# A change to a kernel

A Trainium2 kernel in raw Bass. Each change is traced through the code before it is run; then its result is given, and at the end why.

## The inputs

From the reference program:

~~~python
D_MODEL = 1024
BATCH = 1
SEQ = 256
DEPTH = 2
GRID_W = 64
CTX_LEN = 256
HEAD_DIM = 64
ATTN_WIDTH = D_MODEL // 2
N_Q_HEADS = ATTN_WIDTH // HEAD_DIM
N_KV_HEADS = N_Q_HEADS // 4
GQA_GROUP = N_Q_HEADS // N_KV_HEADS
KV_WIDTH = N_KV_HEADS * HEAD_DIM
POOL_WINDOWS = (2, 4, 8, 16)
N_POOL_GROUPS = len(POOL_WINDOWS)
POOL_WIDTH = D_MODEL // 4
POOL_GROUP = POOL_WIDTH // N_POOL_GROUPS
N_FOURIER_GROUPS = 4
FOURIER_WIDTH = D_MODEL // 4
FOURIER_GROUP = FOURIER_WIDTH // N_FOURIER_GROUPS
MIX_WIDTH = ATTN_WIDTH + POOL_WIDTH + FOURIER_WIDTH
Q_END = ATTN_WIDTH
K_END = Q_END + KV_WIDTH
KV_END = K_END + KV_WIDTH
POOL_END = KV_END + POOL_WIDTH
IN_WIDTH = POOL_END + FOURIER_WIDTH
D_FF = -(-8 * D_MODEL // (3 * 256)) * 256
Q_BLOCK = 128
ROPE_THETA = 10000.0
EPS = 1e-6
DEPTH_2 = 1
D_MIX = D_MODEL
D_ATT = D_MIX // 2
ATT_HEAD_DIM = 64
ATT_HEADS = D_ATT // ATT_HEAD_DIM
D_MLSTM = D_MIX - D_ATT
MLSTM_HEADS = 4
MLSTM_HEAD_DIM = D_MLSTM // MLSTM_HEADS
def setup_inputs(seed=0):
    out = dict(first_inputs(seed))
    for name, value in second_inputs(seed + 1).items():
        if name != "x":
            out[name + "_2"] = value
    return out
def setup_inputs(seed=0):
    import zlib
    import numpy as np
    out = dict(_drawn_inputs(seed))
    spreads = {}
    factors = {'b_ada': 2.732,
     'g_mix': 4.772,
     'g_ffn': 2.847,
     'q_gain': 8.0,
     'k_gain': 8.0,
     'pool_scale': 6.508,
     'b_ada_2': 3.596,
     'norm1_g_2': 8.0,
     'conv_b_2': 64.0,
     'attn_out_g_2': 8.0,
     'mlstm_out_g_2': 8.0,
     'norm2_g_2': 8.0,
     'b_rg_2': 8.0,
     'b_re_2': 34.337,
     'norm_f_g_2': 8.755}
    for name, (base, spread) in spreads.items():
        noise = np.random.default_rng([zlib.crc32(name.encode()), seed]).standard_normal(out[name].shape)
        drawn = base * np.exp(spread * noise) if base else spread * noise
        out[name] = jnp.asarray(drawn.astype(out[name].dtype))
    for name, factor in factors.items():
        out[name] = (out[name] * factor).astype(out[name].dtype)
    return out
~~~

## The kernel

This version passes the check below. Parts that the changes do not touch are left out, as marked.

~~~python
import numpy as np
import concourse.bass as bass
from concourse import mybir
F32 = mybir.dt.float32
F32R = mybir.dt.float32r
BF16 = mybir.dt.bfloat16
I32 = mybir.dt.int32
U32 = mybir.dt.uint32
ALU = mybir.AluOpType
ACT = mybir.ActivationFunctionType
AX = mybir.AxisListType
D = 1024
# ... lines 13 to 15 left out
HALF = 11
# ... lines 17 to 19 left out
BATCH = 8
# ... lines 21 to 24 left out
V_BADA, V_PS, V_QG, V_KG, V_BADA2 = 128, 224, 228, 230, 256
K_POOL, K_DFT, K_R1, K_D, K_RD, K_CD, K_SD = 0, 0, 1024, 1152, 1408, 1664, 1792
K_END = 1920
S_ID, S_BD, S_COS, S_SIN = 0, 128, 256, 512
# ... lines 29 to 91 left out
    half = np.arange(32, dtype=np.float32)
# ... lines 93 to 98 left out
KB = 1024
SCRATCH = 128
BASE = 128 + SCRATCH
SLOTS = 10
ON_PE = (0, 1, 2, 3, 4, 8)
TURNS = (0, 1, 2, 3, 5, 6, 7, 4, 8)
VECTORS_OF = {5: (0, 1), 6: (2,), 7: (2,)}
# ... lines 106 to 108 left out
        self.slot, self.landed, self.fill, self.used, self.after = slot, landed, fill, None, None
# ... lines 110 to 121 left out
        load.after, self.inside[k] = self.inside[k], load
# ... lines 123 to 125 left out
    def __init__(self, parts, n, N, pair=None):
        self.parts, self.n, self.N, self.out, self.pair, self.bank, self.after = parts, n, N, None, pair, None, None
def fm(ap, k):
    return ap.rearrange("p (k n) -> p k n", k=k)
def block_program(nc, A):
# ... lines 131 to 134 left out
    oX, oH, oG, oR, oZ, oS, oW = 0, 16 * KB, 48 * KB, 92 * KB, 156 * KB, 176 * KB, 176 * KB + 9888
# ... lines 136 to 139 left out
    GH = at("GH", [128, HALF, 512], F32R, oG)
    GL = at("GL", [128, HALF, 512], F32R, oG + 22 * KB)
    def slot_at(k):
        return oR + 8 * KB * k if k < 8 else oW + 22 * KB + 8 * KB * (k - 8)
    R = [at(f"R{i}", [128, 2048], F32, slot_at(i)) for i in range(SLOTS)]
# ... lines 145 to 147 left out
    KTr = at("KTr", [128, 512], F32, oZ + 8 * KB)
    Z = at("Z", [128, 4, 640], F32, oZ + 10 * KB)
    TMP = [at(f"TMP{i}", [128, 512], F32, oZ + 2 * KB * i) for i in range(8)]
    RES = at("RES", [128, S_END], F32, oS)
    ONES = at("ONES", [128, 128], F32, oS + 3072)
    VEC = at("VEC", [128, 304], F32, oS + 3584)
    MOD = at("MOD", [128, 3, 48, 3], F32, oS + 4800)
    SG = at("SG", [128, 8, 2], F32, oS + 6528)
    WPF = at("WPF", [128, 4, 128], F32, oS + 6816)
# ... lines 157 to 165 left out
    RSQ = at("RSQ", [128, 512], F32, oG + 22 * KB)
    RSK = at("RSK", [32, 512], F32, oG + 24 * KB)
    HPK = at("HPK", [128, 128], F32, oG + 26 * KB)
    HPR = at("HPR", [128, 2], F32, oG + 26 * KB + 512)
# ... lines 170 to 176 stand in the diff
    QKM = at("QKM", [128, 8, 259], F32, o2)
    QK2 = at("QK2", [128, 8, 256], F32, o2 + 8320)
    TWO = at("TWO", [128, B_END], F32, o2 + 16512)
    GI = at("GI", [4, 256], F32, o2 + 23712)
    GF = at("GF", [4, 256], F32, o2 + 24736)
    SEL = at("SEL", [4, 4, 128], F32, o2 + 25792)
# ... lines 183 to 187 left out
    VA = at("VA", [128, 2, 512], F32, oZ + 8 * KB)
# ... lines 189 to 230 left out
    SLOT = [at(f"SLOT{i}", [128, 2, 256], F32, oH + 16 * KB + 2 * KB * i) for i in range(2)]
# ... lines 232 to 234 left out
    HT = [at(f"HT{i}", [128, 4, 32], F32, oH + 26 * KB + 512 * i) for i in range(2)]
# ... lines 236 to 241 left out
    PS = [nc.alloc_psum_tensor(f"ps{i}", [128, 512], F32) for i in range(8)]
    ident = RES[:, S_ID:S_BD]
# ... lines 244 to 247 left out
    d_ring = [sem(f"d_ring{k}") for k in range(SLOTS)]
    d_cs, d_two2 = sem("d_cs"), sem("d_two2")
    d_res, d_vec, d_wp, d_two, d_wr, d_out = (sem(n) for n in ("d_res", "d_vec", "d_wp", "d_two", "d_wr", "d_out"))
    s_init, s_vt, s_xt, s_x0, s_sc = (sem(n) for n in ("s_init", "s_vt", "s_xt", "s_x0", "s_sc"))
    s_amm, s_at, s_atr, s_mod = (sem(n) for n in ("s_amm", "s_at", "s_atr", "s_mod"))
# ... lines 253 to 256 left out
    s_evi, s_ztr, s_z = (sem(n) for n in ("s_evi", "s_ztr", "s_z"))
    s_hsq, s_hnm, s_hln, s_hex, s_hnd, s_rp, s_rope = (
        sem(n) for n in ("s_hsq", "s_hnm", "s_hln", "s_hex", "s_hnd", "s_rp", "s_rope"))
    s_sco, s_max, s_ex, s_rcp, s_nrm, s_tn, s_pt, s_pv = (
        sem(n) for n in ("s_sco", "s_max", "s_ex", "s_rcp", "s_nrm", "s_tn", "s_pt", "s_pv"))
    s_ot, s_gh, s_gl, s_mx, s_dm = (sem(n) for n in ("s_ot", "s_gh", "s_gl", "s_mx", "s_dm"))
# ... lines 263 to 287 left out
        lo, hi = pair_rows(src)
# ... lines 289 to 294 left out
        return ring.plan(fill, parts=3)
    def const_load(name, n):
        return ring.plan(lambda e, k: e.dma_start(R[k][:, 0:n], A[name]).then_inc(d_ring[k], 16), hold=True)
    tiles, ada = [], []
# ... lines 299 to 328 left out
    def plan_tiles(src, cols, N, fill=0, each=8):
# ... lines 330 to 351 left out
    consts, first_of = [], {}
    for i in range(2):
        N = 512 if i == 0 else 256
# ... lines 355 to 377 left out
        for half in range(2):
# ... lines 379 to 397 left out
            for c in range(4):
                pair = [(down_load(A["w_down"][i], HALF * half + k0, kn, 256 * c), kn) for k0, kn in ((0, 6), (6, 5))]
# ... lines 400 to 425 left out
    N_IN2 = len(pieces)
# ... lines 427 to 442 left out
        for half in range(2):
# ... lines 444 to 456 left out
            copy_of[j] = len(copy_of)
            t.out = (s_evi, 20 + len(copy_of))
    ROWS2 = {j: q for q, j in enumerate(j for j, (name, m) in enumerate(pieces) if name in ("va", "v"))}
# ... lines 460 to 466 stand in the diff
            last_in2 = dict(last_in)
    def bank_of(t):
        return PS[tiles[t].bank]
# ... lines 470 to 489 left out
    def dve_start(e):
        e.memset(ONES[:, :], 1.0).then_inc(s_init, 1)
        e.memset(WPF[:, :, :], 0.0).then_inc(s_init, 1)
# ... lines 493 to 552 left out
    def dve_weigh(e, b, k):
        load, done = weighed[b, k]
        sums, vectors = weighed_sums(b), VECTORS_OF[b]
# ... lines 556 to 586 left out
    def act_ada(e, b):
        p = TURNS.index(b)
        e.wait_ge(s_amm, summed_up(b) if b in VECTORS_OF else multiplied(8 * ON_PE.index(b) + 7))
# ... lines 590 to 593 left out
        elif b == 3:
            e.wait_ge(s_mx, 20)
        e.activation(at_of(b)[:, :], PS[6][:, :], ACT.Copy).then_inc(s_at, 1)
    def pe_ada_turn(e, b):
        p = TURNS.index(b)
        e.wait_ge(s_at, p + 1)
        if p:
            e.wait_ge(s_mod, p)
            e.wait_ge(s_z, 1 if b == 1 else 10 if b in (4, 8) else 5)
        else:
            e.wait_ge(s_init, 6)
        for j in range(4):
            last = e.transpose(PS[7][:, 128 * j:128 * j + 128], at_of(b)[:, 128 * j:128 * j + 128], ident)
        last.then_inc(s_atr, 1)
    def dve_ada(e, b):
        which, c = b // 3, 16 * (b % 3)
        col = (V_BADA + 48 * which if which < 2 else V_BADA2) + c
        mod = MOD[:, which, c:c + 16, :].rearrange("p (g j) r -> p g j r", g=4)
        bias = VEC[:, col:col + 16].rearrange("p (g j) -> p g j", g=4).unsqueeze(3).to_broadcast([128, 4, 4, 3])
        e.wait_ge(s_atr, TURNS.index(b) + 1)
# ... lines 614 to 620 stand in the diff
            pe_ada_turn(e, TURNED_AT[a])
    def act_fill(e, a):
        if a % 8 == 7:
            act_ada(e, ON_PE[a // 8])
    def dve_fill(e, a):
        if a in TURNED_AT:
            dve_ada(e, TURNED_AT[a])
    STREAMS = (1, 2, 2, 1, 1)
# ... lines 629 to 647 left out
    def dve_square(e, n, k, N):
        if k % 2 if n else k >= 6:
            if n and k >= 4:
                e.wait_ge(s_acc, 5 * n + k - 8)
            lo = 256 if n and k == 7 and N == 512 else 0
# ... lines 653 to 684 left out
    def act_rstd(e, n, N, w):
        if n == 0:
            act_warm(e, w)
        parts = [stream(s) for s in range(STREAMS[n])] if n else [slice(0, N)]
# ... lines 689 to 776 left out
    IN_ROOMS = more_rooms("WI", oG + 22 * KB, oG + 30 * KB)
    GU_ROOMS = more_rooms("WG", oG + 14 * KB, oG + 36 * KB)
    IN2_ROOMS = more_rooms("WJ", oG + 8 * KB, oG + 16 * KB)
    fours = {first_of["in", 0]: IN_ROOMS, first_of["in", 1]: IN_ROOMS, first_of["gu", 0, 0]: GU_ROOMS,
             first_of["gu", 1, 0]: GU_ROOMS, first_of["in2"]: IN2_ROOMS}
# ... lines 782 to 786 left out
    room, x, users = {}, 0, [0, 0, 0]
    first_third, t2 = first_of["in2"] + 5, first_of["out2"]
    fours[t2] = OUT2_ROOMS
    for t in range(N_TILES):
        t0 = t - 2 if t - 2 in fours else t - 3 if t - 3 in fours else None
# ... lines 792 to 820 left out
    def dve_high(e, t):
# ... lines 822 to 825 left out
        load, col, K = tiles[t].parts[0]
        e.wait_ge(d_ring[load.slot], load.landed)
        w, H = views(t, 0, load, col, K, room[t][0])
        e.tensor_copy(H, w).then_inc(s_wd, 1)
    def act_split(e, t):
        if t == first_third:
            e.wait_ge(*third.after.used)
        if room[t][2]:
            e.wait_ge(s_mm, room[t][2])
        k0 = 0
        for load, col, K in tiles[t].parts:
            e.wait_ge(d_ring[load.slot], load.landed)
            w, H = views(t, k0, load, col, K, room[t][0])
            last = e.activation(H, w, ACT.Copy)
            k0 += K
        last.then_inc(s_wh, 1)
    def dve_split(e, t):
        e.wait_ge(*high[t])
        k0 = 0
        for load, col, K in tiles[t].parts:
            w, H = views(t, k0, load, col, K, room[t][0])
            L = views(t, k0, load, col, K, room[t][1])[1]
            last = e.tensor_tensor(L, w, H.bitcast(F32), ALU.subtract)
            k0 += K
        last.then_inc(s_wl, 1)
    narrow = {}
    def load_cols(load, K):
        return narrow.get(id(load), 256)
    for i in range(2):
        for half in range(2):
# ... lines 856 to 882 stand in the diff
                e.wait_ge(*bank_free[t0 + j])
            elif tiles[t0 + j].after is not None:
                e.wait_ge(*tiles[tiles[t0 + j].after].out)
        for k in range(8):
            ready(k)
            for j in range(4):
                if k == 0:
                    e.wait_ge(*high[t0 + j])
                b, N = bank_of(t0 + j), tiles[t0 + j].N
                e.matmul(b[:, 0:N], room[t0 + j][0][:, k, :], xh(k, N), start=(k == 0), stop=False)
                e.matmul(b[:, 0:N], room[t0 + j][0][:, k, :], xl(k, N), start=False, stop=False)
        for j in range(4):
            b, N = bank_of(t0 + j), tiles[t0 + j].N
            e.wait_ge(s_wl, t0 + j + 1)
# ... lines 897 to 905 stand in the diff
            elif j >= 4:
                pe_tile(e, t0 + j, xh, xl, None, None if mid is None else lambda: mid(j))
            if after is not None:
                after(j)
    def linear(split, e, t0, n, after=None, begun=0, then=None):
        for t in range(t0 + begun, t0 + 1):
            split(e, t)
        done = max(begun, 1)
# ... lines 914 to 928 left out
    def act_linear(e, t0, n, after=None, begun=0, then=None):
        linear(act_split, e, t0, n, after, begun, then)
    def dve_linear(e, t0, n, after=None, begun=0, then=None):
        linear(dve_split, e, t0, n, after, begun, then)
    hh = lambda k, N: HH[:, k, 0:N]
    hl = lambda k, N: HL[:, k, 0:N]
    gh = lambda k, N: GH[:, k, 0:N]
    gl = lambda k, N: GL[:, k, 0:N]
# ... lines 937 to 946 left out
    def act_in(e, i, j):
        t = first_of["in", i] + j
        N = tiles[t].N
# ... lines 950 to 952 left out
        elif j in ROW_OF:
# ... lines 954 to 959 left out
        e.activation(dst, bank_of(t)[:, 0:N], ACT.Copy).then_inc(s_evi, 1)
    def pe_rows(e, i, j):
        z, nt = ROW_OF[j], tiles[first_of["in", i] + j].N // 128
        e.wait_ge(s_evi, 10 * i + j + 1)
        e.wait_ge(s_mod, 7 if i else 1 if z == 0 else 2)
        if z:
            e.wait_ge(s_z, 5 * i + z)
        for a in range(nt):
            last = e.transpose(PS[7][:, 128 * a:128 * a + 128], ZT[z % 3][:, 128 * a:128 * a + 128], ident)
        last.then_inc(s_ztr, 1)
    def dve_rows(e, i, j):
        z, nt = ROW_OF[j], tiles[first_of["in", i] + j].N // 128
        e.wait_ge(s_ztr, 5 * i + z + 1)
        e.tensor_copy(Z[:, 0:nt, 128 * z:128 * z + 128], PS[7][:, 0:128 * nt].rearrange("p (a n) -> p a n", n=128))\
# ... lines 974 to 980 stand in the diff
        src, n = head_job(i, q)
        e.wait_ge(s_evi, 10 * i + (q + 2 if q else 1))
# ... lines 983 to 990 left out
    def act_head_root(e, i, queries):
        n = head_job(i, 1)[1] if queries else 512
        root, sums = (RSQ[:, 0:n], PS[4][:, 0:n]) if queries else (RSK[:, :], PS[5][0:32, :])
        c = 4 * i + 2 * queries
        e.wait_ge(s_hnm, 2 * i + 1 + queries)
        e.activation(root, sums, ACT.Ln, bias=EB[0:128 if queries else 32, 0:1], scale=1.0 / 64).then_inc(s_kq, 1)
        e.wait_ge(s_kq, c + 1)
        e.activation(root, root, ACT.Exp, scale=-0.5).then_inc(s_kq, 1)
    def dve_head_pick(e, i):
        e.wait_ge(s_mm, first_of["in", i] + 4)
        for h in range(2):
            e.tensor_reduce(HPR[:, h:h + 1], ident[:, 16 * h:128:32], AX.X, ALU.add).then_inc(s_hpk, 1)
# ... lines 1003 to 1026 left out
    def pe_turn_keys(e, i):
        kc = R[consts[i][1].slot]
# ... lines 1029 to 1031 left out
    def pe_turn_queries(e, i, h):
        kc = R[consts[i][1].slot]
# ... lines 1034 to 1095 left out
    def dve_in_end(e, i, j):
# ... lines 1097 to 1114 left out
            dve_rows(e, i, 8)
        for a in fills_of(i, j):
            dve_fill(e, a)
# ... lines 1118 to 1250 stand in the diff
        m, a, n = step2(s)
        if a == 0:
            e.wait_ge(s_rope, 30 + 6 * (m + 1))
        if s:
            e.wait_ge(s_ex, 48 + 2 * s)
# ... lines 1256 to 1260 left out
        for g in range(2):
            e.matmul(PS[4 + g][:, n - 128:n], ident, TWO[:, B_TRI + 128:B_TRI + 256], start=False, stop=True).then_inc(s_sco, 1)
    def dve_max2(e, s):
        n = step2(s)[2]
        for g in range(2):
            v = 48 + 2 * s + g
            e.wait_ge(s_sco, v + 1)
            e.tensor_reduce(stats(v)[:, 0:1], PS[4 + g][:, 0:n], AX.X, ALU.max, negate=True).then_inc(s_max, 1)
    def act_exp2(e, s):
        n = step2(s)[2]
        for g in range(2):
            v = 48 + 2 * s + g
            e.wait_ge(s_max, v + 1)
            if s >= 2:
                e.wait_ge(s_tn, v - 3)
# ... lines 1276 to 1304 left out
    def pe_values2(e, m):
# ... lines 1306 to 1311 left out
        for lo, hi, n in ((0, 128, 1), (128, 256, 2)):
            for j in range(n):
                for g in range(2):
                    c = 128 * m + 64 * g
                    mm = e.matmul(PS[7][64 * g:64 * g + 64, lo:hi], VA[:, j, c:c + 64], PT2[g][:, j, lo:hi], start=(j == 0),
# ... lines 1317 to 1341 left out
    def dve_norms_a(e):
        for m in range(4):
            e.wait_ge(s_hbc, 7 + m)
            e.scalar_tensor_tensor(AO[m], AO[m], VEC[:, V_AG + m:V_AG + m + 1], PS[SPREAD_BANK[m]][:, 0:256], ALU.mult, ALU.mult)                .then_inc(s_hnd, 1)
    def dve_out_copy(e, o, bank, scale=None):
        t = MU[o % 3]
        if o >= 3:
            e.wait_ge(s_gl, o - 2)
        if scale is None:
            e.tensor_copy(t[:, 0:256], bank[:, 0:256]).then_inc(s_ot, 1)
        else:
            e.tensor_scalar(t[:, 0:256], bank[:, 0:256], scale, None, ALU.mult).then_inc(s_ot, 1)
    def dve_out_low(e, o, m, lo):
        e.wait_ge(s_gh, o + 1)
        e.tensor_tensor(GL[:, m, lo:lo + 256], MU[o % 3][:, 0:256], GH[:, m, lo:lo + 256].bitcast(F32), ALU.subtract).then_inc(s_gl, 1)
    def dve_out(e, o, bank, m, lo, scale=None):
        dve_out_copy(e, o, bank, scale)
        dve_out_low(e, o, m, lo)
# ... lines 1360 to 1431 stand in the diff
        T = TMP[m % 7][:, 0:N]
        if j % 2 == 0:
            e.wait_ge(s_mm, t + 1)
            if m >= 7:
                e.wait_ge(s_fl, g - 6)
            e.activation(T, bank_of(t)[:, 0:N], ACT.Silu).then_inc(s_silu, 1)
        else:
            e.wait_ge(s_gu, g + 1)
            e.activation(GH[:, m, 0:N], T, ACT.Copy).then_inc(s_fh, 1)
    def dve_gu(e, i, half, j):
# ... lines 1442 to 1444 left out
        N, g = tiles[t].N, 11 * (2 * i + half) + m
# ... lines 1446 to 1448 left out
        e.tensor_tensor(T, bank_of(t)[:, 0:N], T, ALU.mult).then_inc(s_gu, 1)
# ... lines 1450 to 1453 left out
    def normed(n):
        def ready(k):
            return (s_hl, made(n, k, STREAMS[n] - 1))
# ... lines 1457 to 1463 stand in the diff
            return (s_fl, 11 * (2 * i + half) + k + 1)
# ... lines 1465 to 1477 stand in the diff
                for a in fills[0:1]:
                    pe_fill(e, a)
                if j == KT - 1:
                    pe_last_sum(e, n)
                for a in fills[1:]:
                    pe_fill(e, a)
            return after
        def first_sums(n):
            def inside(j):
                if j == KT - 1:
                    pe_sum(e, n, N)
            return inside
        def gu_after(half, j):
# ... lines 1491 to 1498 left out
            elif (half, j) == (1, 3):
                pe_ada_turn(e, 6)
            elif (half, j) == (1, 17):
                pe_weighed(e, 7)
            elif (half, j) == (1, 19):
                pe_ada_turn(e, 7)
# ... lines 1505 to 1512 stand in the diff
            pe_linear(e, first_of["down", i, half], 8, gh, gl, waiting(e, gated(i, half)),
                      sums(2 * i + 2, None) if half else down_after, first_sums(2 * i + 2) if half else None)
    def act_layer(e, i):
        N, ns = (512, 2) if i == 0 else (256, 1)
        t0 = first_of["in", i]
        if i:
            act_split(e, t0 + 1)
            act_rstd(e, 2, 512, 2)
            act_norm(e, 2, shift_of(1, 0))
        else:
            act_ada(e, 0)
# ... lines 1524 to 1531 stand in the diff
                    x_done(e, key, k, ns)
                act_square(e, n, k, N)
                if k == 6:
                    act_warm(e, n)
                elif k == 7 and N == 512:
                    e.wait_ge(s_xr, XR[key] + 15)
                    act_last_square(e, n)
            return add
# ... lines 1540 to 1542 left out
        def act_gu_end(half, j):
            act_gu(e, i, half, j)
            if i == 0 and (half, j) in ((0, 5), (1, 2), (1, 18)):
                act_ada(e, {(0, 5): 3, (1, 2): 6, (1, 18): 7}[half, j])
# ... lines 1547 to 1553 stand in the diff
        for half in range(2):
            act_linear(e, first_of["gu", i, half], 22, lambda j: act_gu_end(half, j), begun=1 if half else 4,
                       then=first_of["down", i, half])
            act_linear(e, first_of["down", i, half], 8, sums(2 * i + 2, ("down", i, 1)) if half else act_down_end,
                       begun=1, then=(first_of["in2"] if i else first_of["in", 1]) if half else first_of["gu", i, 1])
    def dve_layer(e, i):
        N, ns = (512, 2) if i == 0 else (256, 1)
        t0 = first_of["in", i]
        if i:
            dve_norm(e, 2, both_scales(2, 1, 8, V_GMIX + 8), shift_of(1, 0), t0)
        else:
            dve_first_norm(e, both_scales(0, 0, 8, V_GMIX))
# ... lines 1566 to 1573 stand in the diff
                if k % 2:
                    x_done(e, key, k, ns)
                dve_square(e, n, k, N)
            def after(j):
                dve_residual(e, first_of[key] + j, key, i, j, gate, ns)
                if key == ("down", 0, 0):
                    if j == 1:
                        dve_ada(e, 5)
                    dve_weigh(e, 6, j)
                if n is not None:
                    add(j)
            return after
        def dve_gu_end(half, j):
# ... lines 1587 to 1595 left out
            elif i and half and j == 5:
                dve_sine_part(e)
# ... lines 1598 to 1604 stand in the diff
        for half in range(2):
            dve_linear(e, first_of["gu", i, half], 22, lambda j: dve_gu_end(half, j), begun=1 if half else 4,
                       then=first_of["down", i, half])
            dve_linear(e, first_of["down", i, half], 8, residual(("down", i, half), 40, 2 * i + 2 if half else None),
                       begun=1, then=(first_of["in2"] if i else first_of["in", 1]) if half else first_of["gu", i, 1])
    def sp_positions(e):
        e.wait_ge(s_mx, 30)
# ... lines 1612 to 1655 left out
    def act_copy2(e, j):
# ... lines 1657 to 1665 left out
        elif name in ("va", "v"):
# ... lines 1667 to 1672 left out
        else:
            n, c = conv_of[j]
            e.activation(QKM[:, c, 3:259], src, ACT.Copy).then_inc(s_cv, 1)
            e.activation(QK2[:, c, :], src, ACT.Identity, bias=VEC[:, V_CB + c:V_CB + c + 1],
                         scale=VEC[:, V_CW + 24 + c:V_CW + 24 + c + 1]).then_inc(s_cv, 1)
# ... lines 1678 to 1846 left out
        e.activation(ab, ab, ACT.Exp, scale=-1.0).then_inc(s_mla, 1)
        e.wait_ge(s_mla, 2)
        e.activation(ab, ab, ACT.Ln, bias=ONES[0:4, 0:1]).then_inc(s_mla, 1)
    def act_gate_exps(e):
        e.wait_ge(s_mld, 9)
        e.activation(em, em, ACT.Exp, scale=-1.0).then_inc(s_mla, 1)
# ... lines 1853 to 1877 left out
        e.activation(ss, ss, ACT.Ln, bias=EB[:, 0:1], scale=1.0 / 128).then_inc(s_hr, 1)
# ... lines 1879 to 1881 left out
        e.activation(ss, ss, ACT.Exp, scale=-0.5).then_inc(s_hr, 1)
# ... lines 1883 to 2176 left out
        load.after, latest[k] = latest[k], load
# ... lines 2178 to 2388 left out
        S, g, cols = SLOT[B % 2], X.base // BATCH + B, slice(c0, c1)
# ... lines 2390 to 2462 left out
        slot, count, value = X.rooms[step_of(X, b, j)]
# ... lines 2464 to 2841 left out
~~~

## The check

Each version is built for the chip and then run in the instruction-level simulator with its race detector on. The run must end, and the outputs must be finite and agree with the reference within bounds. A version can fail by a data race, a semaphore race, a deadlock, NaN or inf, wrong values, a read of memory that it has not written, or a refusal by the build. The simulator fills memory that was never written with NaN and refuses most reads of bytes that still belong to an earlier tile.

## Change 1, to the kernel above

~~~diff
--- before.py
+++ after.py
@@ -170,7 +170,7 @@
     MT = [at(f"MT{i}", [128, 512], F32, oH + 12 * KB + 2 * KB * i) for i in range(3)]
     MU = [at(f"MU{i}", [128, 512], F32, oG + 38 * KB + 2 * KB * i) for i in range(3)]
     P1 = [at(f"P{i}", [128, 512], F32, o) for i, o in enumerate(
-        (oH + 18 * KB, oH + 20 * KB, oH + 22 * KB, oH + 8 * KB, oH + 10 * KB))]
+        (oH + 18 * KB, oH + 20 * KB, oH + 22 * KB, oH + 8 * KB, oH + 10 * KB, oH + 6 * KB))]
     PT = [at(f"PT{i}", [128, 4, 256], F32, oH + 24 * KB + 4 * KB * i) for i in range(2)]
     M2H = at("M2H", [128, 8, 256], F32R, oG)
     M2L = at("M2L", [128, 8, 256], F32R, oG + 8 * KB)
@@ -460,7 +460,8 @@
     last_in = {}
     for t, tile in enumerate(tiles):
         j = t - first_of["in2"]
-        tile.bank = t % 4 if j < 0 else j if j < 4 else (j - 4) % 3 if j < N_IN2 else (j - N_IN2) % 4
+        out = next((t - first_of["out", i] for i in range(2) if 0 <= t - first_of["out", i] < 8), None)
+        tile.bank = out % 4 if out is not None else t % 4 if j < 0 else j if j < 4 else (j - 4) % 3 if j < N_IN2 else (j - N_IN2) % 4
         tile.after = last_in.get(tile.bank)
         last_in[tile.bank] = t
         if t < first_of["out2"]:
@@ -614,7 +615,7 @@
         e.tensor_tensor(mod, PS[7][:, :].rearrange("p (j g r) -> p g j r", j=4, g=4)[:, :, :, 0:3], bias, ALU.add).then_inc(s_mod, 1)
     def parameters(stop):
         return max(TURNS.index(b) for b in range(stop)) + 1
-    TURNED_AT = {17: 1, 25: 2}
+    TURNED_AT = {17: 1}
     def pe_fill(e, a):
         pe_ada(e, a)
         if a in TURNED_AT:
@@ -856,27 +857,43 @@
             for j in (20, 21):
                 narrow[id(tiles[first_of["gu", i, half] + j].parts[0][0])] = 128
     bank_free = {}
-    def pe_tile(e, t, xh, xl, ready, mid=None):
-        tile, b = tiles[t], bank_of(t)
-        n, N = tile.n, tile.N
-        H, L = room[t][0:2]
-        K = sum(p[2] for p in tile.parts)
+    def pe_begin(e, t):
+        tile = tiles[t]
         if t in bank_free:
             e.wait_ge(*bank_free[t])
         elif tile.after is not None:
             e.wait_ge(*tiles[tile.after].out)
         e.wait_ge(*high[t])
-        for k in range(K):
+    def pe_high(e, t, xh, xl, ks, ready, begins=True):
+        b, n, N, H = bank_of(t), tiles[t].n, tiles[t].N, room[t][0]
+        for k in ks:
             if ready is not None:
                 ready(k)
-            e.matmul(b[0:n, 0:N], H[:, k, 0:n], xh(k, N), start=(k == 0), stop=False)
+            e.matmul(b[0:n, 0:N], H[:, k, 0:n], xh(k, N), start=(begins and k == ks[0]), stop=False)
             e.matmul(b[0:n, 0:N], H[:, k, 0:n], xl(k, N), start=False, stop=False)
-        if mid is not None:
-            mid()
+    def pe_low(e, t, xh, K):
+        b, n, N, L = bank_of(t), tiles[t].n, tiles[t].N, room[t][1]
         e.wait_ge(s_wl, t + 1)
         for k in range(K):
             last = e.matmul(b[0:n, 0:N], L[:, k, 0:n], xh(k, N), start=False, stop=(k == K - 1))
         last.then_inc(s_mm, 1)
+    def pe_tile(e, t, xh, xl, ready, mid=None):
+        K = sum(p[2] for p in tiles[t].parts)
+        pe_begin(e, t)
+        pe_high(e, t, xh, xl, range(K), ready)
+        if mid is not None:
+            mid()
+        pe_low(e, t, xh, K)
+    def pe_out_first(e, i, xh, xl, ready):
+        t, early, late = first_of["out", i], (4, 5, 0, 6, 1, 7, 2), (3,)
+        pe_begin(e, t)
+        pe_high(e, t, xh, xl, early, ready)
+        pe_values(e, *pair_at(i, len(STEPS[i]) + 2))
+        pe_begin(e, t + 1)
+        pe_high(e, t + 1, xh, xl, early, None)
+        for j in range(2):
+            pe_high(e, t + j, xh, xl, late, ready, begins=False)
+            pe_low(e, t + j, xh, 8)
     def pe_four(e, t0, xh, xl, ready):
         for j in range(4):
             if t0 + j in bank_free:
@@ -897,9 +914,11 @@
             for k in range(8):
                 last = e.matmul(b[:, 0:N], room[t0 + j][1][:, k, :], xh(k, N), start=False, stop=(k == 7))
             last.then_inc(s_mm, 1)
-    def pe_linear(e, t0, n, xh, xl, ready, after=None, mid=None):
+    def pe_linear(e, t0, n, xh, xl, ready, after=None, mid=None, begun=0):
         for j in range(n):
-            if t0 not in fours:
+            if j < begun:
+                pass
+            elif t0 not in fours:
                 pe_tile(e, t0 + j, xh, xl, ready if j == 0 else None, None if mid is None else lambda: mid(j))
             elif j == 0:
                 pe_four(e, t0, xh, xl, ready)
@@ -974,7 +993,7 @@
             .then_inc(s_z, 1)
     FILLS = {3: (8, 9, 10, 11), 4: (12, 13), 5: (14, 15), 6: (16, 17), 7: (18, 19), 8: (20, 21), 9: (22, 23)}
     def fills_of(i, j):
-        return () if i else FILLS.get(j, ())
+        return {8: (38,), 9: (39,)}.get(j, ()) if i else FILLS.get(j, ())
     def head_job(i, q):
         return (KTr[:, :], 512) if q == 0 else (QT[:, q - 1, 0:tiles[first_of["in", i] + 2].N], tiles[first_of["in", i] + 2].N)
     def act_head_square(e, i, q):
@@ -1118,133 +1137,222 @@
         if j == 9:
             dve_rows(e, i, 9)
     A_LAYER, A_STREAM, A_KEYS = (0, 0, 1), (0, 1, 0), (4, 2, 4)
+    STEPS = [[(A, s) for A in group for s in range(8)] for group in ((0, 1), (2,))]
+    MORE_TURNS = (2, 4)
     def stats(v):
         return ST[:, 3 * (v % 16):3 * (v % 16) + 3]
     def bank_out(i, b):
-        return next(tiles[first_of["in", i] + j].out for j in range(6, 10) if (first_of["in", i] + j) % 4 == b)
+        return next(tiles[first_of["in", i] + j].out for j in range(6, 10) if tiles[first_of["in", i] + j].bank == b)
+    def first_vector(A, s):
+        return 16 * A + 2 * s
+    def score_bank(v, g):
+        return PS[(0, 1, 5, 6)[2 * (v // 2 % 2) + g]]
     def pe_scores(e, A, s):
         i, st, m, a, n = A_LAYER[A], A_STREAM[A], s // 2, s % 2, 128 * A_KEYS[A]
+        v = first_vector(A, s)
+        x = STEPS[i].index((A, s))
         if a == 0 and st == 0:
             e.wait_ge(s_rope, 15 * i + 3 * (m + 2))
-        if s or A == 1:
-            e.wait_ge(s_ex, 16 * A + 2 * s)
-        else:
+        if x >= 2:
+            e.wait_ge(s_ex, v - 2)
+        elif x == 0:
             e.wait_ge(*bank_out(i, 0))
             e.wait_ge(*bank_out(i, 1))
+        else:
+            e.wait_ge(s_rope, 15 * i + 15)
+            e.wait_ge(s_at, TURNS.index(MORE_TURNS[i]) + 1)
         for g in range(2):
             r = slice(64 * g, 64 * g + 64)
             q = QT[r, m, 256 * st + 128 * a:256 * st + 128 * a + 128]
-            e.matmul(PS[g][:, 0:n], q, KTr[r, 256 * st:256 * st + n], start=True, stop=True).then_inc(s_sco, 1)
+            e.matmul(score_bank(v, g)[:, 0:n], q, KTr[r, 256 * st:256 * st + n], start=True, stop=True).then_inc(s_sco, 1)
     def dve_max(e, A, s, g):
-        v = 16 * A + 2 * s + g
+        v = first_vector(A, s) + g
         e.wait_ge(s_sco, v + 1)
-        e.tensor_reduce(stats(v)[:, 0:1], PS[g][:, 0:128 * A_KEYS[A]], AX.X, ALU.max, negate=True).then_inc(s_max, 1)
+        e.tensor_reduce(stats(v)[:, 0:1], score_bank(v, g)[:, 0:128 * A_KEYS[A]], AX.X, ALU.max, negate=True).then_inc(s_max, 1)
     def act_exp(e, A, s, g):
-        v, n = 16 * A + 2 * s + g, 128 * A_KEYS[A]
+        v, n = first_vector(A, s) + g, 128 * A_KEYS[A]
         e.wait_ge(s_max, v + 1)
-        if v >= 4:
-            e.wait_ge(s_tn, v - 3)
-        e.activation(P1[v % 4][:, 0:n], PS[g][:, 0:n], ACT.Exp, bias=stats(v)[:, 0:1], accum_out=stats(v)[:, 1:2]).then_inc(s_ex, 1)
+        if v >= 6:
+            e.wait_ge(s_tn, v - 5)
+        e.activation(P1[v % 6][:, 0:n], score_bank(v, g)[:, 0:n], ACT.Exp, bias=stats(v)[:, 0:1], accum_out=stats(v)[:, 1:2])\
+            .then_inc(s_ex, 1)
     def dve_divide(e, A, s, g):
-        v, n = 16 * A + 2 * s + g, 128 * A_KEYS[A]
-        st, P = stats(v), P1[v % 4]
+        v, n = first_vector(A, s) + g, 128 * A_KEYS[A]
+        st, P = stats(v), P1[v % 6]
         e.wait_ge(s_ex, v + 1)
         e.reciprocal(st[:, 2:3], st[:, 1:2]).then_inc(s_rcp, 1)
         e.wait_ge(s_rcp, v + 1)
         e.tensor_scalar(P[:, 0:n], P[:, 0:n], st[:, 2:3], None, ALU.mult).then_inc(s_nrm, 1)
     def pe_turn(e, A, s):
         for g in range(2):
-            v = 16 * A + 2 * s + g
+            v = first_vector(A, s) + g
             e.wait_ge(s_nrm, v + 1)
             if s or A == 1:
                 e.wait_ge(s_pt, v - 1)
             else:
                 e.wait_ge(*bank_out(A_LAYER[A], 2 + g))
             for j in range(A_KEYS[A]):
-                last = e.transpose(PS[2 + g][:, 128 * j:128 * j + 128], P1[v % 4][:, 128 * j:128 * j + 128], ident)
+                last = e.transpose(PS[2 + g][:, 128 * j:128 * j + 128], P1[v % 6][:, 128 * j:128 * j + 128], ident)
             last.then_inc(s_tn, 1)
     def act_turned(e, A, s, g):
-        v, a, nk = 16 * A + 2 * s + g, s % 2, A_KEYS[A]
+        v, a, nk = first_vector(A, s) + g, s % 2, A_KEYS[A]
         e.wait_ge(s_tn, v + 1)
         if A or s >= 2:
             e.wait_ge(s_pv, 8 * A + 2 * (s // 2))
         e.activation(PT[g][:, 0:nk, 128 * a:128 * a + 128], PS[2 + g][:, 0:128 * nk].rearrange("p (j n) -> p j n", n=128),
                      ACT.Copy).then_inc(s_pt, 1)
-    def out_index(A, m):
-        return (0, 4, 16)[A] + m
     def pe_values(e, A, m):
         i, st, nk = A_LAYER[A], A_STREAM[A], A_KEYS[A]
-        bank = PS[4 + m % 2]
+        bank = PS[4]
         e.wait_ge(s_pt, 16 * A + 4 * m + 4)
         e.wait_ge(s_z, 5 * i + 1)
-        if m >= 2 or A == 1:
-            e.wait_ge(s_ot, out_index(A, m) - 1)
+        if m or A == 1:
+            e.wait_ge(s_ot, attention_out(*((A, m - 1) if m else (0, 3))) + 1)
         else:
-            e.wait_ge(s_rope, 15 * i + 9 + 6 * m)
+            e.wait_ge(s_rope, 15 * i + 9)
         for j in range(nk):
             for g in range(2):
                 mm = e.matmul(bank[64 * g:64 * g + 64, 0:256], Z[:, 2 * st + j, 64 * g:64 * g + 64], PT[g][:, j, :], start=(j == 0),
                               stop=(j == nk - 1))
                 if j == nk - 1:
                     mm.then_inc(s_pv, 1)
-    def fills_at(A, s):
-        return {(0, 1): (24,), (0, 3): (25,), (2, 0): (38,), (2, 1): (39,)}.get((A, s), ())
-    def steps_of(group):
-        return [(A, s) for A in group for s in range(8)]
-    def pair_at(steps, x):
-        if x < 3 or x % 2 == 0:
+    MX_OUT = {1: 0, 3: 1, 6: 2, 9: 3}
+    MIX_AT = [{4: ((0, 0), (1, 0)), 5: ((0, 1), (1, 1)), 6: ((0, 2), (1, 2)), 7: ((0, 3), (1, 3)), 8: ((0, 4), (1, 4)),
+               9: ((0, 5), (1, 5)), 11: ((0, 6), (1, 6)), 12: ((0, 7), (1, 7)), 13: ((0, 8), (1, 8)), 14: ((0, 9), (1, 9))},
+              {2: ((2, 0), (2, 2)), 3: ((2, 1), (2, 3)), 4: ((2, 4), (2, 7)), 5: ((2, 5), (2, 8)), 7: ((2, 6), (2, 9))}]
+    MIX = [[op for x in sorted(at) for op in at[x]] for at in MIX_AT]
+    MIX_COPIES = [op for i in range(2) for op in MIX[i] if op[1] not in MX_OUT]
+    def pair_at(i, x):
+        t = x - 3
+        if t < 1 or t % 2 == 0 or t >= len(STEPS[i]):
             return None
-        A, s = steps[x - 2]
+        A, s = STEPS[i][t]
         return A, s // 2
-    def pe_attention(e, group):
-        steps = steps_of(group)
-        for x in range(len(steps) + 2):
-            if x < len(steps):
+    OUTS_AT = [{x: [op for op in MIX_AT[i].get(x, ()) if op[1] in MX_OUT] + [("pair", *pair_at(i, x)) for _ in range(1) if pair_at(i, x)]
+                for x in range(len(STEPS[i]) + 3)} for i in range(2)]
+    OUTS = [op for i in range(2) for x in sorted(OUTS_AT[i]) for op in OUTS_AT[i][x]]
+    def attention_out(A, m):
+        return OUTS.index(("pair", A, m))
+    def out_place(op):
+        if op[0] == "pair":
+            return op[2], 256 * A_STREAM[op[1]]
+        return 4 + MX_OUT[op[1]], 256 * (op[0] % 2)
+    def mix_out(i, S, x):
+        return OUTS.index((S, x))
+    def mix_copy(i, S, x):
+        return MIX_COPIES.index((S, x))
+    def mix_free(i, S, x):
+        return (s_dm, mix_copy(i, S, x) + 1) if x not in MX_OUT else (s_ot, mix_out(i, S, x) + 1)
+    def mix_bank(x):
+        return PS[7][:, 0:512 if x in (4, 7) else 256]
+    def pe_mix(e, i, S, x):
+        kp, kc = R[consts[i][0].slot], R[consts[i][1].slot]
+        o, bank, z = MIX[i].index((S, x)), mix_bank(x), 2 * (S % 2)
+        if o == 0:
+            e.wait_ge(d_ring[consts[i][0].slot], consts[i][0].landed)
+            e.wait_ge(s_z, 5 * i + 5)
+            e.wait_ge(d_wp, 128 * (i + 1))
+            e.wait_ge(s_mod, TURNS.index(MORE_TURNS[i]) + 1)
+        else:
+            e.wait_ge(*mix_free(i, *MIX[i][o - 1]))
+        if x in (0, 2):
+            j = x // 2
+            for a in range(2):
+                for t in range(2):
+                    c = 128 + 128 * j + 64 * a
+                    p = K_POOL + 1024 * t + 256 * (2 * j + a)
+                    last = e.matmul(bank[64 * a:64 * a + 64, :], Z[:, z + t, c:c + 64], kp[:, p:p + 256], start=(t == 0), stop=(t == 1))
+            last.then_inc(s_mx, 1)
+        elif x in (4, 7):
+            j = (x - 4) // 3
+            for t in range(2):
+                last = e.matmul(bank, Z[:, z + t, 384 + 128 * j:512 + 128 * j], kc[:, K_DFT + 512 * t:K_DFT + 512 * t + 512],
+                                start=(t == 0), stop=(t == 1))
+            last.then_inc(s_mx, 1)
+        else:
+            c = mix_copy(i, S, x - 1)
+            d = MT[c % 3]
+            e.wait_ge(s_dm, c + 1)
+            if x in (5, 8):
+                e.matmul(bank, kc[:, K_CD:K_SD], d[:, 0:256], start=True, stop=False)
+                e.matmul(bank, kc[:, K_SD:K_END], d[:, 256:512], start=False, stop=True).then_inc(s_mx, 1)
+            else:
+                e.matmul(bank, WPF[:, MX_OUT[x], :], d[:, 0:256], start=True, stop=True).then_inc(s_mx, 1)
+    def act_mix(e, i, S, x):
+        if x not in MX_OUT:
+            n, c = 512 if x in (4, 7) else 256, mix_copy(i, S, x)
+            e.wait_ge(s_mx, 20 * i + MIX[i].index((S, x)) + 1)
+            e.activation(MT[c % 3][:, 0:n], mix_bank(x), ACT.Copy).then_inc(s_dm, 1)
+    def dve_copied(e, i, op):
+        o = OUTS.index(op)
+        if op[0] == "pair":
+            _, A, m = op
+            e.wait_ge(s_pv, 8 * A + 2 * m + 2)
+            dve_out_copy(e, o, PS[4])
+        else:
+            S, x = op
+            j = MX_OUT[x]
+            scale = VEC[:, V_PS + 2 * i + j:V_PS + 2 * i + j + 1] if j < 2 else None
+            e.wait_ge(s_mx, 20 * i + MIX[i].index((S, x)) + 1)
+            dve_out_copy(e, o, mix_bank(x), scale)
+    def mix_at(i, x, half):
+        return MIX_AT[i].get(x, ())[half:half + 1]
+    def pe_attention(e, i):
+        steps = STEPS[i]
+        n = len(steps)
+        for x in range(n + 2):
+            for op in mix_at(i, x, 0):
+                pe_mix(e, i, *op)
+            if x < n:
                 pe_scores(e, *steps[x])
-            if pair_at(steps, x):
-                pe_values(e, *pair_at(steps, x))
-            if 1 <= x <= len(steps):
-                pe_turn(e, *steps[x - 1])
-            if x < len(steps):
-                for f in fills_at(*steps[x]):
-                    pe_fill(e, f)
-                if steps[x] == (2, 3):
-                    pe_ada_turn(e, 4)
-    def act_attention(e, group):
-        steps = steps_of(group)
-        for x in range(len(steps) + 2):
+            if x == 0:
+                pe_ada_turn(e, MORE_TURNS[i])
+            if pair_at(i, x):
+                pe_values(e, *pair_at(i, x))
+            for op in mix_at(i, x, 1):
+                pe_mix(e, i, *op)
+            if x >= 2:
+                pe_turn(e, *steps[x - 2])
+    def act_attention(e, i):
+        steps = STEPS[i]
+        n = len(steps)
+        for x in range(n + 4):
+            for op in OUTS_AT[i].get(x - 1, ()):
+                act_out(e, OUTS.index(op), *out_place(op))
+            for op in mix_at(i, x, 0):
+                act_mix(e, i, *op)
             for g in range(2):
-                if x < len(steps):
+                if x < n:
                     act_exp(e, *steps[x], g)
+            for op in mix_at(i, x, 1):
+                act_mix(e, i, *op)
             for g in range(2):
-                if 1 <= x <= len(steps):
-                    act_turned(e, *steps[x - 1], g)
-            if x < len(steps):
-                for f in fills_at(*steps[x]):
-                    act_fill(e, f)
-            if pair_at(steps, x):
-                A, m = pair_at(steps, x)
-                act_out(e, out_index(A, m), m, 256 * A_STREAM[A])
-    def dve_attention(e, group):
-        steps = steps_of(group)
-        for x in range(len(steps) + 3):
-            if x < len(steps):
+                if 2 <= x < n + 2:
+                    act_turned(e, *steps[x - 2], g)
+            if n - 1 <= x < n + 1:
+                act_split(e, first_of["out", i] + x - n + 1)
+    def dve_attention(e, i):
+        steps = STEPS[i]
+        n = len(steps)
+        for x in range(n + 4):
+            for op in mix_at(i, x, 0):
+                if op in OUTS:
+                    dve_copied(e, i, op)
+            for g in range(2):
+                if x < n:
+                    dve_max(e, *steps[x], g)
+            if x == 0:
+                dve_ada(e, MORE_TURNS[i])
+            if 1 <= x <= n:
                 for g in range(2):
-                    dve_max(e, *steps[x], g)
-                for f in fills_at(*steps[x]):
-                    dve_fill(e, f)
-                if steps[x] == (2, 3):
-                    dve_ada(e, 4)
-            if pair_at(steps, x):
-                A, m = pair_at(steps, x)
-                e.wait_ge(s_pv, 8 * A + 2 * m + 2)
-                dve_out_copy(e, out_index(A, m), PS[4 + m % 2])
-            if pair_at(steps, x - 1):
-                A, m = pair_at(steps, x - 1)
-                dve_out_low(e, out_index(A, m), m, 256 * A_STREAM[A])
-            if x < len(steps):
-                for g in range(2):
-                    dve_divide(e, *steps[x], g)
+                    dve_divide(e, *steps[x - 1], g)
+            for op in OUTS_AT[i].get(x - 1, ()):
+                dve_out_low(e, OUTS.index(op), *out_place(op))
+            for op in OUTS_AT[i].get(x, ()):
+                if op not in mix_at(i, x, 0):
+                    dve_copied(e, i, op)
+            if n <= x < n + 2:
+                dve_split(e, first_of["out", i] + x - n)
     def step2(s):
         return s // 2, s % 2, 128 * (s % 2 + 1)
     def pe_scores2(e, s):
@@ -1360,72 +1468,10 @@
     def act_out(e, o, m, lo):
         e.wait_ge(s_ot, o + 1)
         e.activation(GH[:, m, lo:lo + 256], MU[o % 3][:, 0:256], ACT.Copy).then_inc(s_gh, 1)
-    MX_COPY, MX_OUT = {0: 0, 2: 1, 4: 2, 5: 3, 7: 4, 8: 5}, {1: 0, 3: 1, 6: 2, 9: 3}
-    MIX = [[(S, x) for x in range(10) for S in group] for group in ((0, 1), (2,))]
-    SPLIT_AT = (10, 4)
-    def mix_out(i, S, x):
-        return 20 + MX_OUT[x] if i else 8 + 2 * MX_OUT[x] + S
-    def mix_copy(i, S, x):
-        return 12 + MX_COPY[x] if i else 2 * MX_COPY[x] + S
-    def mix_free(i, S, x):
-        return (s_dm, mix_copy(i, S, x) + 1) if x in MX_COPY else (s_ot, mix_out(i, S, x) + 1)
     for i in range(2):
+        end = (32, 48)[i]
         for j in range(4):
-            t = first_of["out", i] + j
-            o = max(o for o in range(len(MIX[i])) if o % 4 == tiles[t].bank)
-            bank_free[t] = mix_free(i, *MIX[i][o])
-    def pe_mixers(e, i):
-        kp, kc = R[consts[i][0].slot], R[consts[i][1].slot]
-        e.wait_ge(d_ring[consts[i][0].slot], consts[i][0].landed)
-        e.wait_ge(s_z, 5 * i + 5)
-        e.wait_ge(d_wp, 128 * (i + 1))
-        for o, (S, x) in enumerate(MIX[i]):
-            bank, z = PS[o % 4], 2 * (S % 2)
-            if o >= 4:
-                e.wait_ge(*mix_free(i, *MIX[i][o - 4]))
-            if x in (0, 2):
-                j = x // 2
-                for a in range(2):
-                    for t in range(2):
-                        c = 128 + 128 * j + 64 * a
-                        p = K_POOL + 1024 * t + 256 * (2 * j + a)
-                        last = e.matmul(bank[64 * a:64 * a + 64, 0:256], Z[:, z + t, c:c + 64], kp[:, p:p + 256],
-                                        start=(t == 0), stop=(t == 1))
-                last.then_inc(s_mx, 1)
-            elif x in (4, 7):
-                j = (x - 4) // 3
-                for t in range(2):
-                    last = e.matmul(bank[:, :], Z[:, z + t, 384 + 128 * j:512 + 128 * j],
-                                    kc[:, K_DFT + 512 * t:K_DFT + 512 * t + 512], start=(t == 0), stop=(t == 1))
-                last.then_inc(s_mx, 1)
-            else:
-                c = mix_copy(i, S, x - 1)
-                d = MT[c % 3]
-                e.wait_ge(s_dm, c + 1)
-                if x in (5, 8):
-                    e.matmul(bank[:, 0:256], kc[:, K_CD:K_SD], d[:, 0:256], start=True, stop=False)
-                    e.matmul(bank[:, 0:256], kc[:, K_SD:K_END], d[:, 256:512], start=False, stop=True).then_inc(s_mx, 1)
-                else:
-                    e.matmul(bank[:, 0:256], WPF[:, MX_OUT[x], :], d[:, 0:256], start=True, stop=True).then_inc(s_mx, 1)
-    def act_mixers(e, i):
-        for o, (S, x) in enumerate(MIX[i]):
-            if x in MX_COPY:
-                n, c = 512 if x in (4, 7) else 256, mix_copy(i, S, x)
-                e.wait_ge(s_mx, 20 * i + o + 1)
-                e.activation(MT[c % 3][:, 0:n], PS[o % 4][:, 0:n], ACT.Copy).then_inc(s_dm, 1)
-            else:
-                act_out(e, mix_out(i, S, x), 4 + MX_OUT[x], 256 * (S % 2))
-            if o == SPLIT_AT[i]:
-                act_split(e, first_of["out", i])
-    def dve_mixers(e, i):
-        for o, (S, x) in enumerate(MIX[i]):
-            if x in MX_OUT:
-                j = MX_OUT[x]
-                scale = VEC[:, V_PS + 2 * i + j:V_PS + 2 * i + j + 1] if j < 2 else None
-                e.wait_ge(s_mx, 20 * i + o + 1)
-                dve_out(e, mix_out(i, S, x), PS[o % 4], 4 + j, 256 * (S % 2), scale)
-            if o == SPLIT_AT[i] + 2:
-                dve_split(e, first_of["out", i])
+            bank_free[first_of["out", i] + j] = (s_ex, end - 2) if j < 2 else (s_pt, end)
     def act_gu(e, i, half, j):
         t, m = first_of["gu", i, half] + j, j // 2
         N, g = tiles[t].N, 11 * (2 * i + half) + m
@@ -1457,7 +1503,10 @@
         return ready
     def mixed(i):
         def ready(k):
-            return (s_gl, (5 + k if k < 4 else 2 + 2 * k) if i == 0 else 17 + k)
+            if k < 4:
+                return (s_gl, attention_out(2 if i else 1, k) + 1)
+            x = next(x for x in MX_OUT if MX_OUT[x] == k - 4)
+            return (s_gl, mix_out(i, 2 if i else 1, x) + 1)
         return ready
     def gated(i, half):
         def ready(k):
@@ -1465,13 +1514,13 @@
         return ready
     def waiting(e, ready):
         return lambda k: e.wait_ge(*ready(k))
-    GAP = {1: tuple(range(26, 32)), 2: tuple(range(32, 38)), 3: tuple(range(40, 44)), 4: tuple(range(44, 48))}
+    GAP = {1: tuple(range(24, 32)), 2: tuple(range(32, 38)), 3: tuple(range(40, 44)), 4: tuple(range(44, 48))}
     def pe_layer(e, i):
         N = 512 if i == 0 else 256
         pe_linear(e, first_of["in", i], 10, hh, hl, waiting(e, normed(2 * i)), lambda j: pe_in_end(e, i, j),
                   lambda j: pe_in_mid(e, i, j))
-        pe_attention(e, (2,) if i else (0, 1))
-        pe_mixers(e, i)
+        pe_attention(e, i)
+        pe_out_first(e, i, gh, gl, waiting(e, mixed(i)))
         def sums(n, key):
             def after(j):
                 fills = GAP.get(n, ()) if j == KT - 1 else ()
@@ -1505,8 +1554,7 @@
         def down_after(j):
             if i == 0 and j == 1:
                 pe_ada_turn(e, 5)
-        pe_linear(e, first_of["out", i], 8, gh, gl, waiting(e, mixed(i)), sums(2 * i + 1, ("out", i)),
-                  first_sums(2 * i + 1))
+        pe_linear(e, first_of["out", i], 8, gh, gl, None, sums(2 * i + 1, ("out", i)), first_sums(2 * i + 1), begun=2)
         for half in range(2):
             pe_linear(e, first_of["gu", i, half], 22, hh, hl, waiting(e, normed(2 * i + 1)) if half == 0 else None,
                       lambda j: gu_after(half, j))
@@ -1524,8 +1572,7 @@
             act_split(e, t0)
             act_first_norm(e, lambda k: MOD[:, 0, k, 0:1])
         act_linear(e, t0, 10, lambda j: act_in_end(e, i, j), begun=4)
-        act_attention(e, (2,) if i else (0, 1))
-        act_mixers(e, i)
+        act_attention(e, i)
         def sums(n, key):
             def add(k):
                 if k % 2 == 0:
@@ -1547,7 +1594,7 @@
             if i and half and j == 10:
                 act_tables(e)
         t1 = first_of["gu", i, 0]
-        act_linear(e, first_of["out", i], 8, sums(2 * i + 1, ("out", i)), begun=1, then=t1)
+        act_linear(e, first_of["out", i], 8, sums(2 * i + 1, ("out", i)), begun=2, then=t1)
         act_split(e, t1 + 1)
         act_rstd(e, 2 * i + 1, N, 2 * i + 1)
         act_norm(e, 2 * i + 1, shift_of(i, 24))
@@ -1566,8 +1613,7 @@
         for t in range(t0 if i == 0 else t0 + 1, t0 + 4):
             dve_split(e, t)
         dve_linear(e, t0, 10, lambda j: dve_in_end(e, i, j), begun=4)
-        dve_attention(e, (2,) if i else (0, 1))
-        dve_mixers(e, i)
+        dve_attention(e, i)
         e.wait_ge(s_mod, parameters(3 * (i + 1)))
         def residual(key, gate, n=None):
             def add(k):
@@ -1598,7 +1644,7 @@
             elif i and half and j == 7:
                 dve_cosine_part(e)
         t1 = first_of["gu", i, 0]
-        dve_linear(e, first_of["out", i], 8, residual(("out", i), 16, 2 * i + 1), begun=1, then=t1)
+        dve_linear(e, first_of["out", i], 8, residual(("out", i), 16, 2 * i + 1), begun=2, then=t1)
         dve_norm(e, 2 * i + 1, both_scales(2 * i + 1, i, 32, V_GFFN + 8 * i), shift_of(i, 24), t1)
         for t in range(t1 + 1, t1 + 4):
             dve_split(e, t)
~~~

### Trace

1. Hunks in order.
- `P1` gains a sixth buffer at `oH + 6 * KB`.
- "out" tiles take bank `out % 4`.
- `TURNED_AT` loses 25.
- `pe_tile` is split into `pe_begin/pe_high/pe_low`; `pe_out_first` and `begun` in `pe_linear` are new.
- Layer 1 `fills_of` gives 38, 39.
- The attention rewrite uses score banks 0, 1, 5, 6, values in PS[4] only, mixers in PS[7], `v % 6`, and a new `OUTS` order for `s_ot/s_gh/s_gl`.
- The mixer functions are removed and `bank_free` is rewritten.
- `mixed` has new counts; `GAP[1]` starts at 24; the layers use `begun=2`.

2. Banks of tiles. A layer holds 10+8+22+8+22+8 = 78 tiles. Out 0 starts at 10, formerly bank 2 and now 0; gu starts at 18, bank 2, and its `after` is tile 16 (out 6, bank 2). Out 1 starts at 88, 88%4 = 0, unchanged. `last_in` is built from the new banks, so the chain follows. Closed.

3. Score banks. `(0, 1, 5, 6)[2 * (v // 2 % 2) + g]`: step 0 (v=0,1) uses 0,1; step 1 uses 5,6; step 14 (v=28,29) uses 0,1. `e.wait_ge(s_ex, v - 2)` at v=4 needs 2, meaning v=0,1 have been read. Layer 1 step 0 has v=32, banks 0,1. `bank_free` of (s_ex, 30) and (s_ex, 46) covers v=28,29 and v=44,45. Banks 2,3 wait for s_pt 32 or 48. All exact.

4. Is PS[6] still an ada accumulator when step 1 writes it? Layer 0 fills end with 23 at j=9, and 23%8 = 7 makes `act_ada(e, 2)` copy PS[6]. PE waits `s_at >= TURNS.index(2)+1 = 3` at x=1. In layer 1 fill 39 is now in the in phase and the wait is 8, the place of 4. Fill 24 moved to `GAP[1]`, after the scores; PE's turn of step 15 waited on `s_nrm`, which follows `s_ex`. PS[5] is covered by `s_rope` 15 or 30. Closed.

5. PS[7]. `pe_ada_turn` at x=0 waits s_z 5 or 10; the first mix waits s_mod 3 or 8. `dve_ada` sits in x=0 after the max, and PE issues the turn after scores 0, so no cycle. Each later mix waits `mix_free` of the one before. The residual's `parameters(3)` = 3 and `parameters(6)` = 8 are both reached.

6. P1 with six buffers. `act_exp` v=6 waits s_tn 1, so v=0 has been transposed; v=31 waits 26, v=25. PE turns step x-3 at x-1, ahead of exp x. The new bytes, oH+6..8 KiB, miss P3 (8), P4 (10), MT (12..18), P0..P2 (18..24) and PT (24..32). Whatever else is declared there is left out. The first write, v=5, follows PE scores issued after all in-tile matmuls.

7. PT and PS[4]. Pair (0,0) has t=1, x=4, and needs s_pt 4, given by turns at x=2,3. Step 2's `act_turned` at x=4 waits s_pv 2; PE issues values before that turn. A=1, s=0 is at x=10 and needs s_pv 8, from pair (0,3), also at x=10 and earlier. Values wait `s_ot` of the previous pair, copied by DVE two iterations before. The last pair, x=18, is outside PE's loop (0..17) and is issued by `pe_out_first` with `len+2` = 18.

8. OUTS in layer 0: 0 pair00; 1,2 (0,1),(1,1); 3 pair01; 4,5 x=3 ops; 6 pair02; 7 pair03; 8,9 x=6 ops; 10 pair10; 11,12 x=9 ops; 13, 14, 15 pairs. Layer 1: 16,17 at x=3; 18; 19; 20,21 at x=7; 22; 23. The total is 24, the old total. Does DVE block on a low it has yet to issue? A first-half copy precedes the lows of x-1. x=5: o=1, no wait. x=7: o=4 waits s_gl 2, lows 0..2 issued by x=6. x=11: o=8 waits 6, lows to 6 done. x=14: o=11 waits 9, lows 8,9 issued at x=12. Then o=12 waits 10 and o=13 waits 11, low 10 issued at x=13. Layer 1 x=7: o=20 waits 18, low 17 at x=4; o=21 waits 19, low 18 at x=5. No block. The low waits `s_gh`, so a MU reuse is also behind ACT's read.

9. At x=14 PE issues (0,9), values, (1,9), while DVE copies (0,9), (1,9), pair. (1,9) needs s_ot 12 from the first-half copy; values need s_ot 11. No circle.

10. MT. The copy list has 12 in layer 0 and 6 in layer 1, total 18. Layer 0 c=6 ((0,5)) reuses MT[0] of c=3, consumed by (1,3); c=7 reuses c=4, consumed by (0,5). Layer 1: (2,7) is c=15 over c=12, consumed by (2,1); (2,8) is c=17 over c=14, consumed by (2,5) just before it on PE. ACT waits for `s_mx` of the producing mix, and matmuls complete in program order (the Trainium skill, TensorE page). Closed.

11. `pe_out_first`. Order 4,5,0,6,1,7,2 with s_gl 3,6,11,10,14,13,15 in layer 0; k=3 needs 16. Low 14 is issued by DVE at x=17, with its `act_out` in ACT x=17, neither needing the last values. Then values need s_pt 32, ACT x=17. DVE x=18 copies and x=19 lows. ACT's loop reaches n+3 = 19 and issues `act_out` 15. The splits (ACT x=15,16; DVE x=16,17) precede this. `start` is set once at k=4; the late call has `begins=False`; banks 0 and 1 each hold one open group, so no `first_mm` clears another (PSUM page of the Trainium skill). `s_mm` still goes t, t+1.

12. `pe_linear` with `begun=2` skips tiles 0,1 but still calls `after(j)`. Tiles 2,3 wait s_pt. The inside of `linear` is partly left out; `range(t0 + begun, t0 + 1)` is empty and `done = 2`.

13. Ring. Loads 24 and 25 are held until out ends. Their planned place is left out; two of them with four out loads and two constants make 8 of 10 slots, so a blocked out load is not shown. Constants' `used` is also left out; in layer 1 the kernel op x=2 moved from position 2 to 1 and x=8 from 8 to 7, both earlier, so an old count still covers them.

14. `act_ada(e, 4)` now runs in layer 1's in phase. Where `at_of(4)` lies and what its hidden branch waits for is left out. Its PE wait s_z 10 and bank PS[6] are in order.

15. GL and GH early writes. GL[0] overlays RSQ at oG+22 KiB; its first low follows x=4 values, after PE's `s_rope` 15 wait. GL[4..7] at oG+30..38 KiB follow `s_mx`, so every in matmul has read its rooms. `bank_out` and `mix_out` names are all redefined.

16. No printed line gives a fault. The riskiest access is step 1's write of PS[6], closed by `e.wait_ge(s_at, TURNS.index(MORE_TURNS[i]) + 1)`; the remaining doubts are the neighbours of P1[5], `at_of(4)` and the ring, all left out. The forecast is a pass.

Verdict before the run: it passes the check (chance of passing: 79 in 100).

### Result

The version passed the check. It also gave the right result on a Trainium2 chip.

## Why change 1 passed

A near version failed with a data race:

~~~text
PsumBankConflict: PSUM bank conflict (core 0): Activation READ(ps7) and the earlier PE WRITE(ps7) both use PSUM bank 7, partitions 0-31, and nothing orders them: the earlier instruction is PE instruction #456 and engine Activation is only synchronized with PE instructions through #454.
Prior Instruction I-5867 :  PE Matmult out=[dt.float32@ps7_set+256:[[512, 64], [1, 256]]] in=[dt.float32@R9_63_set+1024:[[2048, 128], [1, 256]], dt.float32@Z_70_set+2048:[[2560, 128], [1, 64]]] start_tensor_calc=False stop_tensor_calc=True tile_size=(128, 64) tile_position=(0, 0) 
[cut]
~~~

From that version to this one (the hunks that bear on the fault; 7 others are left out):

~~~diff
--- before.py
+++ after.py
@@ -1202,29 +1202,25 @@
         e.activation(PT[g][:, 0:nk, 128 * a:128 * a + 128], PS[2 + g][:, 0:128 * nk].rearrange("p (j n) -> p j n", n=128),
                      ACT.Copy).then_inc(s_pt, 1)
-    def values_bank(m):
-        return PS[4][:, 256 * (m % 2):256 * (m % 2) + 256]
     def pe_values(e, A, m):
         i, st, nk = A_LAYER[A], A_STREAM[A], A_KEYS[A]
-        bank = values_bank(m)
+        bank = PS[4]
         e.wait_ge(s_pt, 16 * A + 4 * m + 4)
         e.wait_ge(s_z, 5 * i + 1)
-        if m >= 2:
-            e.wait_ge(s_ot, attention_out(A, m - 2) + 1)
-        elif A == 1:
-            e.wait_ge(s_ot, attention_out(0, m + 2) + 1)
+        if m or A == 1:
+            e.wait_ge(s_ot, attention_out(*((A, m - 1) if m else (0, 3))) + 1)
         else:
             e.wait_ge(s_rope, 15 * i + 9)
         for j in range(nk):
             for g in range(2):
-                mm = e.matmul(bank[64 * g:64 * g + 64, :], Z[:, 2 * st + j, 64 * g:64 * g + 64], PT[g][:, j, :], start=(j == 0),
+                mm = e.matmul(bank[64 * g:64 * g + 64, 0:256], Z[:, 2 * st + j, 64 * g:64 * g + 64], PT[g][:, j, :], start=(j == 0),
                               stop=(j == nk - 1))
                 if j == nk - 1:
                     mm.then_inc(s_pv, 1)
-    MX_COPY, MX_OUT = {0: 0, 2: 1, 4: 2, 5: 3, 7: 4, 8: 5}, {1: 0, 3: 1, 6: 2, 9: 3}
-    MIX_AT = [{4: ((0, 0), (1, 0)), 5: ((0, 1), (1, 1)), 6: ((0, 2), (1, 2)), 7: ((0, 3), (1, 3)), 8: ((0, 4),), 9: ((1, 4),),
-               10: ((0, 5), (1, 5)), 11: ((0, 6), (1, 6)), 12: ((0, 7),), 13: ((1, 7),), 14: ((0, 8), (1, 8)), 15: ((0, 9), (1, 9))},
-              {1: ((2, 0),), 2: ((2, 1), (2, 2)), 3: ((2, 3),), 4: ((2, 4),), 5: ((2, 5),), 6: ((2, 6),), 7: ((2, 7),), 8: ((2, 8),),
-               9: ((2, 9),)}]
+    MX_OUT = {1: 0, 3: 1, 6: 2, 9: 3}
+    MIX_AT = [{4: ((0, 0), (1, 0)), 5: ((0, 1), (1, 1)), 6: ((0, 2), (1, 2)), 7: ((0, 3), (1, 3)), 8: ((0, 4), (1, 4)),
+               9: ((0, 5), (1, 5)), 11: ((0, 6), (1, 6)), 12: ((0, 7), (1, 7)), 13: ((0, 8), (1, 8)), 14: ((0, 9), (1, 9))},
+              {2: ((2, 0), (2, 2)), 3: ((2, 1), (2, 3)), 4: ((2, 4), (2, 7)), 5: ((2, 5), (2, 8)), 7: ((2, 6), (2, 9))}]
     MIX = [[op for x in sorted(at) for op in at[x]] for at in MIX_AT]
+    MIX_COPIES = [op for i in range(2) for op in MIX[i] if op[1] not in MX_OUT]
     def pair_at(i, x):
         t = x - 3
@@ -1245,18 +1241,12 @@
         return OUTS.index((S, x))
     def mix_copy(i, S, x):
-        return 12 + MX_COPY[x] if i else 2 * MX_COPY[x] + S
+        return MIX_COPIES.index((S, x))
     def mix_free(i, S, x):
-        return (s_dm, mix_copy(i, S, x) + 1) if x in MX_COPY else (s_ot, mix_out(i, S, x) + 1)
-    def mix_columns(i, S, x):
-        if x in (4, 7):
-            return 0, 512
-        h = (x in (2, 5, 8)) if i else S
-        return 256 * h, 256 * h + 256
-    def mix_bank(i, S, x):
-        lo, hi = mix_columns(i, S, x)
-        return PS[7][:, lo:hi]
+        return (s_dm, mix_copy(i, S, x) + 1) if x not in MX_OUT else (s_ot, mix_out(i, S, x) + 1)
+    def mix_bank(x):
+        return PS[7][:, 0:512 if x in (4, 7) else 256]
     def pe_mix(e, i, S, x):
         kp, kc = R[consts[i][0].slot], R[consts[i][1].slot]
-        o, bank, z = MIX[i].index((S, x)), mix_bank(i, S, x), 2 * (S % 2)
+        o, bank, z = MIX[i].index((S, x)), mix_bank(x), 2 * (S % 2)
         if o == 0:
             e.wait_ge(d_ring[consts[i][0].slot], consts[i][0].landed)
@@ -1264,10 +1254,6 @@
             e.wait_ge(d_wp, 128 * (i + 1))
             e.wait_ge(s_mod, TURNS.index(MORE_TURNS[i]) + 1)
-        lo, hi = mix_columns(i, S, x)
-        for h in range(2):
-            if lo < 256 * h + 256 and hi > 256 * h:
-                before = [op for op in MIX[i][:o] if mix_columns(i, *op)[0] <= 256 * h < mix_columns(i, *op)[1]]
-                if before:
-                    e.wait_ge(*mix_free(i, *before[-1]))
+        else:
+            e.wait_ge(*mix_free(i, *MIX[i][o - 1]))
         if x in (0, 2):
             j = x // 2
~~~

The case turns on sharing a PSUM bank. The message enforces, and the Trainium skill's PSUM page states, that two engines may not access one bank × quadrant together, even at disjoint columns.

The near version split PS[7] into column halves. Its `before` list made `pe_mix` wait only for earlier ops overlapping its own half. The named matmul writes `ps7_set+256` and reads Z offset 2048 = 3·640+128 and constant offset 1024. That is op (1, 0), t=1, a=0. The Activation read is likely `act_mix` of (0, 0) in columns 0:256: the message prints no instruction for the read. Nothing ordered the pair.

This version keeps one op at a time in the bank: `e.wait_ge(*mix_free(i, *MIX[i][o - 1]))`. For (1, 0) that is `s_dm` ≥ 1, the completed read of (0, 0).

The near `values_bank(m)` also splits PS[4] into column halves, with its explicit `s_ot` wait two pairs back; but its `s_pt` wait covers DVE's read of the other half, since ACT's `act_out` of the preceding pair waits for that copy before `act_turned`. The message does not name it. Here the wait is on the preceding pair's `s_ot`.

The stricter waits do not block: `mix_at` puts the two ops of an x on either side of the scores, and the first op's copy is issued on ACT or DVE before the second's. The version passed in the simulator and gave the right result on a chip.

The trace in hindsight. Step 5 decided it with "Each later mix waits `mix_free` of the one before", and step 7 did the same for PS[4]. Step 8 showed that DVE does not block on a low it has yet to issue, and step 9 that the serial chain does not block at x=14; recounting `OUTS` gives the same indices, 24 in all. Step 16 called PS[6] the riskiest access, while the near run points at PS[7].

Steps 6, 12, 13 and 14 leaned on left-out lines: what else is declared at `oH + 6 * KB`, the rest of `linear`, the ring slots and `at_of(4)`. The pass settles these for this version in the simulator, and the chip's result was right. The slot sum in step 13 stays an estimate.

To carry over. When a change moves several producers and readers into one PSUM bank, check that each PE write waits for the other engine's last access anywhere in that bank and quadrant, not only in its own columns, and then that the stricter chain still fits the issue order of each queue.
